# A change to a kernel

A Trainium2 kernel in raw Bass. Each change is traced through the code before it is run; then its result is given, and at the end why.

## The inputs

From the reference program:

~~~python
D_MODEL = 1024
BATCH = 1
SEQ = 256
DEPTH = 2
MEM_LEN = 256
HEAD_DIM = 64
ROPE_THETA = 10000.0
NORM_EPS = 1e-6
BLOCK = 128
SWA_HEADS = 8
SWA_KV_HEADS = 2
SWA_WINDOW = 128
MLA_HEADS = 8
MLA_Q_RANK = 384
MLA_KV_RANK = 256
MLA_NOPE_DIM = 64
MLA_ROPE_DIM = 32
MLA_V_DIM = 64
A_Q = SWA_HEADS * HEAD_DIM
A_KV = SWA_KV_HEADS * HEAD_DIM
EVEN_IN = A_Q + 2 * A_KV + MLA_Q_RANK + MLA_KV_RANK + MLA_ROPE_DIM
EVEN_SPLITS = [A_Q, A_Q + A_KV, A_Q + 2 * A_KV, A_Q + 2 * A_KV + MLA_Q_RANK,
               A_Q + 2 * A_KV + MLA_Q_RANK + MLA_KV_RANK]
EVEN_OUT = SWA_HEADS * HEAD_DIM + MLA_HEADS * MLA_V_DIM
DIL_HEADS = D_MODEL // HEAD_DIM
DIL_PATTERNS = ((128, 1), (512, 4), (2048, 16))
X_HEADS = 4
X_HEAD_DIM = 128
FFN_HIDDEN = -(-8 * D_MODEL // (3 * 256)) * 256
GRID_W = 64
CTX_LEN = 256
EPS = 1e-6
POOL_WINDOWS = (2, 4, 8, 16)
POOL_GROUPS = 4
POOL_GROUP_DIM = D_MODEL // 16
POOL_WIDTH = POOL_GROUPS * POOL_GROUP_DIM
SGU_CHUNK = 128
SGU_HEADS = 4
NA_KH = 8
def setup_inputs(seed=0):
    out = dict(first_inputs(seed))
    for name, value in second_inputs(seed + 1).items():
        if name != "x":
            out[name + "_2"] = value
    return out
def setup_inputs(seed=0):
    import zlib
    import numpy as np
    out = dict(_drawn_inputs(seed))
    spreads = {}
    factors = {'l0_mix_norm': 8.0,
     'l0_sinks': 7.463,
     'l0_q_norm': 8.0,
     'l0_kv_norm': 8.0,
     'l0_x_norm': 8.0,
     'l0_mem_norm': 8.0,
     'l0_ffn_norm': 6.231,
     'l1_mix_norm': 8.0,
     'l1_x_norm': 8.0,
     'l1_mem_norm': 8.0,
     'l1_ffn_norm': 6.571,
     'ctx_2': 21.48,
     'pool_scale_2': 2.708,
     'na_rpb_2': 7.528,
     'c_ctx_2': 8.0}
    for name, (base, spread) in spreads.items():
        noise = np.random.default_rng([zlib.crc32(name.encode()), seed]).standard_normal(out[name].shape)
        drawn = base * np.exp(spread * noise) if base else spread * noise
        out[name] = jnp.asarray(drawn.astype(out[name].dtype))
    for name, factor in factors.items():
        out[name] = (out[name] * factor).astype(out[name].dtype)
    return out
~~~

## The kernel

This version passes the check below. Parts that the changes do not touch are left out, as marked.

~~~python
from contextlib import ExitStack
import numpy as np
import concourse.bass as bass
from concourse import mybir
F32 = mybir.dt.float32
F32R = mybir.dt.float32r
I32 = mybir.dt.int32
ACT = mybir.ActivationFunctionType
ALU = mybir.AluOpType
AX = mybir.AxisListType
P = 128
D = 1024
KD = D // P
S = 256
# ... lines 15 to 20 left out
BANK = 512
SLOT = 2048
NRAW = 2
# ... lines 24 to 40 left out
        for name, rows in vecs:
# ... lines 42 to 107 left out
def build(nc, A, out):
    vcol = vec_columns()
    ctx = ExitStack()
    with ctx:
        def sb(name, shape, dt=F32):
            return ctx.enter_context(nc.sbuf_tensor(name, shape, dt))
        def sem(name):
            return ctx.enter_context(nc.semaphore(name))
        XC = sb("resid", [P, KD, 2 * S])
        AT = sb("normed", [P, 2, KD, 2 * S], F32R)
        HR = sb("inner", [P, 2, 4096], F32R)
        RAW = sb("raw", [P, NRAW, SLOT])
        WH = sb("w_high", [P, NSPLIT, SLOT], F32R)
        WL = sb("w_low", [P, NSPLIT, SLOT], F32R)
        WK = sb("work", [P, 6400])
        BIAS = sb("bias", [P, NB, NA_H, S])
# ... lines 124 to 126 left out
        SM = sb("scores", [P, 3, BANK])
# ... lines 128 to 131 left out
        MODC = sb("mod", [P, 96, 2])
        MGAIN = sb("mgain", [P, 2, KD, 2])
        SILC = sb("silc", [P, KD, 32])
# ... lines 135 to 138 left out
        PSACC = [ctx.enter_context(nc.psum_tensor(f"acc{i}", [P, BANK], F32)) for i in range(4)]
        PSS = [ctx.enter_context(nc.psum_tensor(f"pss{i}", [P, BANK], F32)) for i in range(2)]
        PST = ctx.enter_context(nc.psum_tensor("pst", [P, BANK], F32))
        PSO = ctx.enter_context(nc.psum_tensor("pso", [P, BANK], F32))
        SKEW = nc.dram_tensor("skew", [2, 120, 64, 127], F32, kind="Internal").ap()
        def const(name, rows=P):
            lo, hi = CONST_COLS[name]
            return CST[0:rows, lo:hi]
        ident, ones = const("ident"), const("ones")
        def view(t, base, shape, p0=0, p1=P):
            n = 1
            for x in t.shape[1:]:
                n *= x
            dims, step = [], 1
            for k in reversed(shape):
                dims.insert(0, [step, k])
                step *= k
            assert base + step <= n
            return bass.AP(tensor=t[:].tensor, offset=p0 * n + base, ap=[[n, p1 - p0]] + dims)
        def wk(base, *shape, **kw):
            return view(WK, base, shape, **kw)
        class Pair:
            def __init__(self, high, low):
                self.high, self.low = high, low
# ... lines 163 to 168 left out
        at_pair = Pair(AT[:, 0], AT[:, 1])
# ... lines 170 to 192 left out
        vs = wk(2048, 4, S)
        pool_a = wk(3072, NB, 4, S)
# ... lines 195 to 201 stand in the diff
        wpool = view(MASK, 1024, (2, P))
        ot = hr(0, 8, S)
# ... lines 204 to 208 left out
        order = []
        def kp(w):
            return w.rearrange("(k p) n -> p k n", p=P)
        def part(src, base, n, at=0):
            return (base, n, at, src)
        def unit(*parts, words=SLOT, split=True):
            order.append((split, words, parts))
        def full(w, cols=256):
            kt = w.shape[0] // P
# ... lines 218 to 221 left out
        def modulation(n):
# ... lines 223 to 229 stand in the diff
            n = FFN2 // P * T // 2048
# ... lines 231 to 244 left out
        unit(part(kp(A["l0_w_ukv"]), 0, 1024))
        for l in range(2):
# ... lines 247 to 275 stand in the diff
                unit(part(w[:, :, c:c + 256], 0, 256))
            for b, (name, kt) in enumerate(BR):
# ... lines 278 to 282 left out
            for kind, c in ffn2_turns(T):
# ... lines 284 to 289 stand in the diff
                        unit(part(kp(A["w_ff2_2"][l])[:, tiles * c:tiles * (c + 1), m:m + cols], 0, cols))
# ... lines 291 to 301 left out
        slot_of, landed, total = {}, {}, [0] * NRAW
# ... lines 303 to 307 left out
        def two_blocks(q, k, scale, mask, v, dst, dv, h, sink=None):
# ... lines 309 to 313 left out
        swa_tasks = [two_blocks(halves(q_t(4, S), h, 0, S), swa_k[64 * (h % 2):64 * (h % 2) + 64, h // 4, :],
                                64 ** -0.5, swa, [va[:, b, 64 * (h // 4):64 * (h // 4) + 64] for b in range(NB)],
                                ot.tiles(h // 2, h // 2 + 1), 64, h, sink=h) for h in range(SWA_H)]
        mla_tasks = [two_blocks(mq[0:96, h, :], mk[0:96, h, :], 96 ** -0.5, causal,
                                [mv[:, b, 64 * h:64 * h + 64] for b in range(NB)],
                                ot.tiles(4 + h // 2, 5 + h // 2), 64, h) for h in range(MLA_H)]
        dil_tasks = [two_blocks(halves(q_t(8, S), h, 0, S), halves(k_t(8, S), h, 0, S), 64 ** -0.5, dil,
                                [v_dil[:, b, 64 * h:64 * h + 64] for b in range(NB)],
                                ot.tiles(h // 2, h // 2 + 1), 64, h) for h in range(DIL_H)]
        x_tasks = [two_blocks(q_t(4, S)[:, h, :], k_t(4, S)[:, h, :], 128 ** -0.5, None,
                              [v_x[:, b, P * h:P * h + P] for b in range(NB)], ot.tiles(h, h + 1), P, h)
                   for h in range(X_H)]
        def na_tasks(l):
            T = 2 * S if l == 0 else S
            q, k = q_t(4, T), k_t(4, 2 * S)
            tasks = [dict(q=[halves(q, h, P * b, P * b + P)],
# ... lines 330 to 332 left out
                          dst=ot_na(T).tiles(h // 2, h // 2 + 1).tokens(0, S) if h % 2 and b else None)
# ... lines 334 to 339 left out
        first_in = sem("first_in")
        x_in, mem_in, ctx_in = sem("x_in"), sem("mem_in"), sem("ctx_in")
        masks_in = sem("masks_in")
        angles = sem("angles")
        w_full = [sem(f"w_full{i}") for i in range(NRAW)]
# ... lines 345 to 350 stand in the diff
        chain = {e: sem("chain_" + e) for e in ("act", "dve", "pool")}
        sq_done = sem("sq_done")
        val_done = sem("val_done")
        high_done = sem("high_done")
        stored = sem("stored")
# ... lines 356 to 366 left out
        o_full = sem("o_full")
        o_free = sem("o_free")
# ... lines 369 to 371 left out
        skew_w = sem("skew_w")
        bias_in = sem("bias_in")
        sgu_in = sem("sgu_in")
        b2_in = sem("b2_in")
        pad_zero = sem("pad_zero")
# ... lines 377 to 382 stand in the diff
            per = BANK // T
            return [list(range(i, min(i + per, m))) for i in range(0, m, per)]
        def arrive(eng):
            eng.drain().then_inc(phase, 1)
# ... lines 387 to 407 left out
        def mem_chunks():
            return chunks(at_pair.tokens(S, 2 * S), KD, S)
# ... lines 410 to 416 stand in the diff
                fence(pe, st)
# ... lines 418 to 428 left out
            def bank():
                g = st["acc"]
                st["acc"] += 1
                if g >= 4:
                    pe.wait_ge(acc_free[g % 4], g // 4)
                return PSACC[g % 4]
# ... lines 435 to 466 left out
            def project(n, src, T=S, ready=None, m=2, kt=KD):
                for i in range(n):
                    turned(grid(take(kt, m * P), kt, m * P), [P * j for j in range(m)], src, kt, T, ready=ready)
                    used()
            def values(n, src=None, blocks=(0, 1), ready=None):
                for i in range(n):
# ... lines 473 to 512 stand in the diff
                for k in range(nt):
                    st["sq"] += 1
                    pe.wait_ge(sq_done, st["sq"])
                    ins = mm(b[:, 0:T], ones, sq[:, k, 0:T], start=k == 0, stop=k == nt - 1)
                ins.then_inc(acc_full, 1)
            def rotate(raw, rot, name):
                first_rotated[name] = st["acc"]
                for r in raw:
                    b = bank()
                    p0, n = r.start_partition(), r.shape[0]
                    for j in range(r.shape[1]):
# ... lines 524 to 533 stand in the diff
                        pe.wait_ge(s_free, i - 1)
                    at = 0
                    for q, keys in zip(t["q"], t["keys"]):
                        for k in keys:
# ... lines 538 to 550 stand in the diff
                        pe.wait_ge(t_copied, i)
                    for q in range(t["nq"]):
                        for kb in range(t["kb"]):
                            at = (t["kb"] * q + kb) * P
# ... lines 555 to 560 stand in the diff
                    lo, dv, c = t["out"]
                    n = P * t["nq"]
                    for kb in range(t["kb"]):
                        ins = mm(PSO[lo:lo + dv, c:c + n], t["v"][kb], PT[:, i % 2, n * kb:n * kb + n],
                                 start=kb == 0, stop=kb == t["kb"] - 1)
                    ins.then_inc(o_full, 1)
# ... lines 567 to 574 stand in the diff
                st["store"] += -(-KD // per)
# ... lines 576 to 595 left out
# ... lines 596 to 602 stand in the diff
                    project(1, at_pair, ready=ready)
# ... lines 604 to 631 left out
                    for t in range(NB):
                        c = slice(P * t, P * t + P)
                        b = bank()
                        product(b[:].rearrange("p (h d) -> p h d", h=8),
                                [((ckvn.high[:, k, c], ckvn.low[:, k, c]), (heads(wh, k), heads(wl, k)))
                                 for k in range(2)]).then_inc(acc_full, 1)
                    used()
# ... lines 639 to 655 stand in the diff
                project(1, at_pair.tokens(S, 2 * S))
# ... lines 657 to 693 stand in the diff
# ... lines 694 to 743 left out
                ready = by_tile(T)
                project(4, at_pair, T, ready=ready)
                mean_square(sq2 if T == 2 * S else sq1, KD, T)
# ... lines 747 to 755 stand in the diff
# ... lines 756 to 760 left out
            for t in range(NB):
                for j in range(2):
# ... lines 763 to 765 left out
                    ins.then_inc(acc_full, 1)
            assert st["unit"] == len(order)
        @block.gpsimd
        def _(pool):
# ... lines 770 to 785 stand in the diff
# ... lines 786 to 788 left out
            def attention(tasks):
                for t in tasks:
                    i = st["task"]
                    pool.wait_ge(inv_done, i + 1)
                    p = SM[:, i % 3, 0:S]
# ... lines 794 to 799 stand in the diff
                                      ap=[[126, 64], [15 * 64 * 127, NA_H], [1, 64]])
                        dst = BIAS[64 * (r % 2):64 * (r % 2) + 64, r // 2, :, 64 * i:64 * i + 64]
                        pool.dma_start(dst, src).then_inc(bias_in, 16)
                pool.wait_ge(bias_in, 16 * 16 * (l + 1))
                win = const("window")
# ... lines 805 to 811 stand in the diff
            rope(mla_raw, cos_mla, first_rotated["mla"])
            go()
# ... lines 814 to 819 stand in the diff
            attention(dil_tasks)
# ... lines 821 to 823 left out
            for l in range(2):
# ... lines 825 to 831 left out
                attention(na_tasks(l))
# ... lines 833 to 839 stand in the diff
# ... lines 840 to 848 left out
            def bank():
                g = st["acc"]
                st["acc"] += 1
                act.wait_ge(acc_full, g + 1)
                return PSACC[g % 4], acc_free[g % 4]
            def split(n=1):
                for _ in range(n):
                    s = st["split"]
                    if s >= len(split_ids):
                        return
                    st["split"] += 1
                    u = split_ids[s]
                    act.wait_ge(w_full[slot_of[u]], landed[u])
                    if s >= NSPLIT:
                        act.wait_ge(*split_free[s - NSPLIT])
                    nw = order[u][1]
                    nc.scalar.activation(WH[:, s % NSPLIT, 0:nw], RAW[:, slot_of[u], 0:nw], ACT.Copy)\
                        .then_inc(w_high, 1)
            def copy_out(dst, src=lambda b: b[:, 0:BANK]):
                b, free = bank()
                nc.scalar.activation(dst, src(b), ACT.Copy).then_inc(free, 1)
            def residual(n):
                st["res"] = list(range(st["acc"], st["acc"] + n))
                st["acc"] += n
# ... lines 873 to 882 left out
            def tmp_like(i, d):
                return view(TMP, BANK * (i % 2), tuple(d.shape[1:]))
# ... lines 885 to 897 left out
            def attention(tasks):
                first = st["task"]
                def probs(j):
                    act.wait_ge(t_full, j + 1)
                    if j >= 2:
                        act.wait_ge(o_full, j - 1)
                    nc.scalar.activation(PT[:, j % 2, :], PST[:], ACT.Copy).then_inc(t_copied, 1)
                def output(j):
                    d = tasks[j - first]["dst"]
                    if d is not None:
                        st["lot"] += 1
                        highs([d], ready=(o_free, st["lot"]))
                for t in tasks:
                    i = st["task"]
                    act.wait_ge(max_done, i + 1)
                    n = BANK // t["nq"]
                    for j in range(t["nq"]):
                        s = SM[:, i % 3, n * j:n * j + n]
                        ins = nc.scalar.activation(s, s, ACT.Exp, bias=STAT[:, i % 3, j:j + 1],
                                                   accum_out=STAT[:, i % 3, 4 + j:5 + j])
                    if t["sink"] is not None:
                        ins = nc.scalar.activation(STAT[:, i % 3, 2:4], STAT[:, i % 3, 0:2], ACT.Exp,
                                                   bias=SINK[:, 0, t["sink"]:t["sink"] + 1])
                    ins.then_inc(exp_done, 1)
                    if i > first:
                        probs(i - 1)
                    if i > first + 2:
                        output(i - 3)
                    st["task"] += 1
# ... lines 927 to 939 stand in the diff
# ... lines 940 to 947 left out
            st["res"] = mem_banks
# ... lines 949 to 958 stand in the diff
                    copy_out(swa_raw[0], shape2)
# ... lines 960 to 1001 left out
# ... lines 1002 to 1007 stand in the diff
# ... lines 1008 to 1011 left out
# ... lines 1012 to 1018 stand in the diff
                first = st["res"]
# ... lines 1020 to 1034 left out
                for i in range(2):
                    copy_out(q_t(4, S)[:, 2 * i:2 * i + 2, :], shape2)
# ... lines 1037 to 1059 stand in the diff
                                act.wait_ge(stored, st["store"])
                            nc.scalar.activation(SM[:, i % 2, :], b[:], ACT.Silu).then_inc(free, 1)
                            st["sig"] += 1
                            split()
# ... lines 1064 to 1087 stand in the diff
                for g in range(4):
                    lo = 64 * (g % 2)
                    act.dma_start(wpool[lo:lo + 64, g // 2, lo:lo + 64], A["w_pool_2"][l, g]).then_inc(b2_in, 16)
                act.dma_start(sgu_b, A["sgu_b_2"][l:l + 1].rearrange("o h p -> o (h p)")).then_inc(b2_in, 16)
# ... lines 1092 to 1153 left out
                for kind, c in ffn2_turns(T):
                    if kind == "in":
                        for m in range(0, tiles, 2):
                            for n in banks(2, T):
                                b, free = bank()
                                g, i = st["acc"] - 1, st["sig"]
                                if m or c or n[0]:
                                    act.wait_ge(stored, st["store"])
                                nc.scalar.activation(SM[:, i % 2, :], b[:], ACT.Relu).then_inc(relu_done, 1)
                                st["sig"] += 1
# ... lines 1164 to 1169 stand in the diff
            squares(XC, sq1, KD, S, res=True)
# ... lines 1171 to 1175 left out
            act.drain().then_inc(chain["act"], 1)
            act.wait_ge(chain["act"], 2)
            act.dma_start(out[0].rearrange("(b p) d -> p b d", p=P), out_nat).then_inc(out_sem, 16)
            act.wait_ge(out_sem, 16)
            assert st["split"] == len(split_ids)
        @block.vector
        def _(dve):
            st = {"phase": 0, "chain": 0, "acc": 0, "task": 0, "rot": 0, "sig": 0, "split": 0, "store": 0, "mod": 0,
                  "relu": 0}
            go = lambda: fence(dve, st)
            V = nc.vector
            pending = []
            def link(ins):
                st["chain"] += 1
                ins.then_inc(chain["dve"], 1)
                dve.wait_ge(chain["dve"], st["chain"])
            def bank():
                g = st["acc"]
                st["acc"] += 1
                dve.wait_ge(acc_full, g + 1)
                return PSACC[g % 4], acc_free[g % 4]
            def own(free):
                dve.wait_ge(free, (st["acc"] - 1) // 4 + 1)
            def split(n=1):
                for _ in range(n):
                    s = st["split"]
                    if s >= len(split_ids):
                        return
                    st["split"] += 1
                    u = split_ids[s]
                    dve.wait_ge(w_high, s + 1)
                    nw = order[u][1]
                    V.tensor_tensor(WL[:, s % NSPLIT, 0:nw], RAW[:, slot_of[u], 0:nw],
                                    WH[:, s % NSPLIT, 0:nw].bitcast(F32), ALU.subtract).then_inc(w_low, 1)
                    raw_free[u] = (w_low, s + 1)
            def tmp_like(i, d):
                return view(TMP, BANK * (i % 2), tuple(d.shape[1:]))
            def low():
                i, d = pending.pop(0)
                dve.wait_ge(high_done, i + 1)
                V.tensor_tensor(d.low, tmp_like(i, d.low), d.high.bitcast(F32), ALU.subtract).then_inc(stored, 1)
# ... lines 1217 to 1277 left out
            def memory(l, lo=0, hi=4):
                gain = vcol[f"l{l}_mem_norm"]
                for n, d in list(enumerate(mem_chunks()))[lo:hi]:
# ... lines 1281 to 1284 left out
                        ins = V.tensor_scalar(t[:, j, :], memn[:, k, :], VEC[:, gain + k:gain + k + 1], None, ALU.mult)
# ... lines 1286 to 1292 stand in the diff
                four = lambda a: a.rearrange("p (j c) -> p j c", c=4)
                for s in range(2):
                    cols = b[:].rearrange("p (c j r) -> p j c r", c=4, r=32)[:, 0:n // 2, :, s]
                    ins = V.tensor_tensor(four(MODC[:, m:m + 2 * n, s]), cols, four(VEC[:, bm:bm + 2 * n]), ALU.add)
                ins.then_inc(free, 1)
                st["mod"] += n
# ... lines 1299 to 1330 left out
            def attention(tasks):
                first = st["task"]
# ... lines 1333 to 1342 left out
                def output(i):
                    t = tasks[i - first]
                    if t["dst"] is not None:
                        dve.wait_ge(o_full, i + 1)
                        n = room()
# ... lines 1348 to 1355 stand in the diff
                    if i >= 3:
# ... lines 1357 to 1372 left out
                        ins = V.tensor_scalar(nmax, nmax, SINK[:, 1, h:h + 1], None, ALU.min)
# ... lines 1374 to 1386 stand in the diff
            link(V.tensor_copy(posf, TMP[:, 0, 0:S].bitcast(I32)))
# ... lines 1388 to 1405 left out
            split(NSPLIT)
# ... lines 1407 to 1413 stand in the diff
                    split()
# ... lines 1415 to 1432 left out
                else:
                    split(12)
                    st["acc"] += 12
                    go()
# ... lines 1437 to 1448 stand in the diff
                split(4)
# ... lines 1450 to 1465 stand in the diff
                        for m in range(0, tiles, 2):
# ... lines 1467 to 1473 left out
                            V.tensor_tensor(TMP[:, i % 2, :], SM[:, st["sig"] % 2, :], b[:], ALU.mult).then_inc(free, 1)
                            st["sig"] += 1
# ... lines 1476 to 1488 stand in the diff
                for which in range(2):
                    gcol = vcol[f"norm{which + 1}_g_2"] + 8 * l
                    for s in range(2):
                        m = 48 * l + 24 * which + 8
# ... lines 1493 to 1503 stand in the diff
                nb = T // P
# ... lines 1505 to 1566 left out
                for kind, c in ffn2_turns(T):
                    if kind == "in":
                        for m in range(0, tiles, 2):
                            for n in banks(2, T):
# ... lines 1571 to 1574 left out
                                V.tensor_tensor(TMP[:, i % 2, :], SM[:, st["sig"] % 2, :], b[:], ALU.mult)\
                                    .then_inc(free, 1)
                                st["sig"] += 1
# ... lines 1578 to 1583 stand in the diff
# ... lines 1584 to 1591 left out
        def _(sp):
            for at, i in enumerate(landing):
                if at >= NRAW:
                    sp.wait_ge(*raw_free[landing[at - NRAW]])
                for base, n, col, src in order[i][2]:
                    kt = src.shape[1]
# ... lines 1598 to 1619 left out
~~~

## The check

Each version is built for the chip and then run in the instruction-level simulator with its race detector on. The run must end, and the outputs must be finite and agree with the reference within bounds. A version can fail by a data race, a semaphore race, a deadlock, NaN or inf, wrong values, a read of memory that it has not written, or a refusal by the build. The simulator fills memory that was never written with NaN and refuses most reads of bytes that still belong to an earlier tile.

## Change 1, to the kernel above

~~~diff
--- before.py
+++ after.py
@@ -195,7 +195,7 @@
         po = wk(5120, 2, 2 * S)
         y_t = lambda T: wk(0, KD, T)
         out_nat, out_t = wk(0, NB, D), wk(2048, KD, S)
-        lines = view(SM, 0, (2, 127), p1=120)
+        lines = wk(0, 2, 127, p1=120)
         sgu_b = SM[0:1, 0, :]
         sgu_t = view(MASK, 0, (4, P))
         raw_sgu = view(MASK, 512, (4, P))
@@ -223,7 +223,7 @@
             for l, c in mod_units[len(mod_used):len(mod_used) + n]:
                 unit(part(kp(A["w_mod_2"][l])[:, :, c:c + 256], 0, 256), split=False)
                 mod_used.append(1)
-        MOD_SWA, MOD_X, MOD_FFN, MOD_MIX, MOD_DIL, MOD_FINAL, MOD_POOL = 8, 4, 4, 8, 8, 4, 4
+        MODS = 8
         FFN_CHUNKS = [(0, 8), (8, 8), (16, 6)]
         ffn_turns = [("in", 0), ("in", 1), ("out", 0), ("in", 2), ("out", 1), ("out", 2)]
         def ffn2_turns(T):
@@ -247,29 +247,26 @@
             n = f"l{l}_"
             if l:
                 full(A["l1_w_qkv"])
-            modulation(MOD_DIL if l else MOD_SWA)
+            modulation(MODS)
             full(A[n + "w_out"])
             full(A[n + "w_xkv"])
             full(A[n + "w_xq"])
-            modulation(MOD_X)
             full(A[n + "w_xo"], 512)
-            modulation(MOD_FFN)
             for kind, c in ffn_turns:
                 first, tiles = FFN_CHUNKS[c]
                 if kind == "in":
                     for m in range(first, first + tiles, 2):
                         for name in ("w_gate", "w_up"):
                             unit(part(kp(A[n + name])[:, :, P * m:P * m + 256], 0, 256))
+                        if c < 2:
+                            modulation(1)
                 else:
                     for m in range(0, D, 256):
                         unit(part(kp(A[n + "w_down"])[:, first:first + tiles, m:m + 256], 0, 256), words=tiles * 256)
-            modulation(MOD_FINAL if l else MOD_MIX)
         BR = (("w_pool_out_2", 2), ("w_sgu_out_2", 2), ("w_attn_out_2", 4))
         for l in range(2):
             T = 2 * S if l == 0 else S
             w = kp(A["w_in_2"][l])
-            if l == 0:
-                modulation(MOD_POOL)
             for c in range(0, 768, 256):
                 unit(part(w[:, :, c:c + 256], 0, 256))
             for c in range(768, 2304, 256):
@@ -284,6 +281,8 @@
                 if kind == "in":
                     for m in range(P * tiles * c, P * tiles * (c + 1), 256):
                         unit(part(kp(A["w_ff1_2"][l])[:, :, m:m + 256], 0, 256))
+                        if l == 0:
+                            modulation(1)
                 else:
                     cols = SLOT // tiles
                     for m in range(0, D, cols):
@@ -345,6 +344,7 @@
         w_high = sem("w_high_done")
         w_low = sem("w_low_done")
         w_free = sem("w_free")
+        rows_copied = sem("rows_copied")
         acc_full = sem("acc_full")
         acc_free = [sem(f"acc_free{i}") for i in range(4)]
         phase = sem("phase")
@@ -377,6 +377,7 @@
         out_sem = sem("out_sem")
         split_free = {}
         first_rotated = {}
+        ffn_split = []
         raw_free = {}
         block = ctx.enter_context(nc.Block())
         def banks(m, T):
@@ -410,7 +411,8 @@
         FIRST = 4
         @block.tensor
         def _(pe):
-            st = {"phase": 0, "acc": 0, "unit": 0, "split": 0, "task": 0, "sq": 0, "lot": 0, "freed": 0, "store": 0}
+            st = {"phase": 0, "acc": 0, "unit": 0, "split": 0, "task": 0, "sq": 0, "lot": 0, "freed": 0, "store": 0,
+                  "lots": 0}
             mm = nc.tensor.matmul
             waited = [0]
             def go():
@@ -473,40 +475,28 @@
                     straight(grid(take(KD, 256), KD, 256), 256, src or at_pair, KD, list(blocks), ready)
                     used()
             class Modulation:
-                def __init__(self, n):
-                    assert n % 2 == 0 and n <= 8
-                    self.n, self.i, self.b = n, 0, bank() if n else None
-                def step(self, n=1):
-                    for _ in range(min(n, self.n - self.i)):
-                        u = st["unit"]
-                        assert not order[u][0]
-                        st["unit"] += 1
-                        pe.wait_ge(w_full[slot_of[u]], landed[u])
-                        w = RAW[:, slot_of[u], :].rearrange("p (k n) -> p k n", k=KD)
-                        r, c = 32 * (self.i // 2), 256 * (self.i % 2)
-                        for k in range(KD):
-                            ins = mm(self.b[r:r + 32, c:c + 256], SILC[:, k, :], w[:, k, :],
-                                     start=k == 0, stop=k == KD - 1)
-                        self.i += 1
-                        if self.i < self.n:
-                            ins.then_inc(w_free, 1)
-                            st["freed"] += 1
-                            raw_free[u] = (w_free, st["freed"])
-                        else:
-                            ins.then_inc(acc_full, 1)
-                            raw_free[u] = (acc_full, st["acc"])
-                            st["mod_bank"] = st["acc"] - 1
-                def end(self):
-                    self.step(self.n)
-            def modulation(n):
-                Modulation(n).end()
-            def modulation_columns(n):
-                g, rows = st["mod_bank"], 16 * n
-                pe.wait_ge(acc_free[g % 4], g // 4 + 1)
+                def __init__(self, b):
+                    self.i, self.b = 0, b
+                def step(self):
+                    u = st["unit"]
+                    assert not order[u][0] and self.i < MODS
+                    st["unit"] += 1
+                    pe.wait_ge(w_full[slot_of[u]], landed[u])
+                    w = RAW[:, slot_of[u], :].rearrange("p (k n) -> p k n", k=KD)
+                    r, c = 32 * (self.i // 2), 256 * (self.i % 2)
+                    for k in range(KD):
+                        ins = mm(self.b[r:r + 32, c:c + 256], SILC[:, k, :], w[:, k, :],
+                                 start=k == 0, stop=k == KD - 1)
+                    self.i += 1
+                    ins.then_inc(w_free, 1)
+                    st["freed"] += 1
+                    raw_free[u] = (w_free, st["freed"])
+            def modulation_columns():
+                st["lots"] += 1
+                pe.wait_ge(rows_copied, st["lots"])
                 b = bank()
                 for c in range(4):
-                    ins = nc.tensor.transpose(b[:, P * c:P * c + rows], SM[0:rows, 2, P * c:P * c + P],
-                                              ident[0:rows, 0:rows])
+                    ins = nc.tensor.transpose(b[:, P * c:P * c + P], SM[:, 2, P * c:P * c + P], ident)
                 ins.then_inc(acc_full, 1)
             def mean_square(sq, nt, T):
                 b = bank()
@@ -524,10 +514,9 @@
                         ins = mm(b[p0:p0 + n, S * j:S * j + S], rot[p0:p0 + n, p0:p0 + n], r[:, j, :],
                                  start=True, stop=True)
                     ins.then_inc(acc_full, 1)
-            def attention(tasks, nmod=0):
+            def attention(tasks, mod=None):
                 first = st["task"]
                 last = first + len(tasks)
-                mod = Modulation(nmod)
                 def scores(i):
                     t = tasks[i - first]
                     if i >= 2:
@@ -538,13 +527,8 @@
                             ins = mm(PSS[i % 2][:, at:at + S], q, k, start=True, stop=True)
                             at += S
                     ins.then_inc(s_full, 1)
-                scores(first)
-                scores(first + 1)
-                for i in range(first, last):
+                def turn(i):
                     t = tasks[i - first]
-                    if i + 2 < last:
-                        scores(i + 2)
-                    mod.step()
                     pe.wait_ge(p_done, i + 1)
                     pe.wait_ge(p_done_dve, i + 1)
                     if i >= 1:
@@ -555,6 +539,8 @@
                             to = (t["nq"] * kb + q) * P
                             ins = nc.tensor.transpose(PST[:, to:to + P], SM[:, i % 3, at:at + P], ident)
                     ins.then_inc(t_full, 1)
+                def output(i):
+                    t = tasks[i - first]
                     pe.wait_ge(t_copied, i + 1)
                     if st["lot"] > 0 and (i == first or tasks[i - first - 1]["dst"] is not None):
                         pe.wait_ge(o_free, st["lot"])
@@ -567,8 +553,17 @@
                     if t["dst"] is not None:
                         st["lot"] += 1
                         st["store"] += 1
-                if nmod:
-                    mod.end()
+                scores(first)
+                scores(first + 1)
+                for i in range(first, last):
+                    if i + 2 < last:
+                        scores(i + 2)
+                    if mod and (i - first) % (len(tasks) // MODS) == 0:
+                        mod.step()
+                    turn(i)
+                    if i > first:
+                        output(i - 1)
+                output(last - 1)
                 st["task"] = last
             def by_tile(T):
                 base, per = st["store"], BANK // T
@@ -596,7 +591,6 @@
             for l in range(2):
                 if l:
                     mean_square(sq1, KD, S)
-                    modulation_columns(MOD_MIX)
                 ready = by_tile(S)
                 st["store"] += 4
                 if l == 0:
@@ -639,17 +633,17 @@
                     go()
                     rotate(mla_raw, const("rot_mla"), "mla")
                     go()
-                    attention(swa_tasks + mla_tasks, MOD_SWA)
+                    attention(swa_tasks + mla_tasks, Modulation(PSACC[(st["acc"] + 3) % 4]))
                 else:
                     project(8, at_pair, ready=ready)
                     values(4)
                     go()
                     rotate(dil_raw, const("rot64"), "dil")
                     go()
-                    attention(dil_tasks, MOD_DIL)
+                    attention(dil_tasks, Modulation(PSACC[(st["acc"] + 3) % 4]))
                 need(st["store"])
                 project(1, ot)
-                modulation_columns(MOD_DIL if l else MOD_SWA)
+                modulation_columns()
                 project(3, ot)
                 project(1, at_pair.tokens(S, 2 * S))
                 mean_square(sq1, KD, S)
@@ -657,37 +651,34 @@
                 values(2, blocks=(2, 3))
                 project(2, at_pair, ready=by_tile(S))
                 go()
-                attention(x_tasks, MOD_X)
+                attention(x_tasks)
                 need(st["store"])
-                project(1, ot, m=4, kt=4)
-                modulation_columns(MOD_X)
-                project(1, ot, m=4, kt=4)
-                modulation(MOD_FFN)
+                project(2, ot, m=4, kt=4)
                 mean_square(sq1, KD, S)
-                modulation_columns(MOD_FFN)
                 ready = by_tile(S)
                 done = {}
+                mod = Modulation(PSO)
+                ffn_split.append(st["split"])
                 for kind, c in ffn_turns:
                     tiles = FFN_CHUNKS[c][1]
                     if kind == "in":
-                        project(tiles, at_pair, ready=ready)
+                        for m in range(0, tiles, 2):
+                            project(2, at_pair, ready=ready)
+                            if c < 2:
+                                mod.step()
+                            elif m == 0:
+                                modulation_columns()
                         st["store"] += tiles // 2
                         done[c] = st["store"]
                     else:
                         need(done[c])
                         project(4, hidden(c, S), kt=tiles)
-                modulation(MOD_FINAL if l else MOD_MIX)
             mean_square(sq1, KD, S)
-            modulation_columns(MOD_FINAL)
             go()
             for l in range(2):
                 T = 2 * S if l == 0 else S
                 blocks = list(range(T // P))
-                if l == 0:
-                    modulation(MOD_POOL)
                 mean_square(sq2, KD, 2 * S)
-                if l == 0:
-                    modulation_columns(MOD_POOL)
                 ready = by_tile(2 * S)
                 values(1, blocks=blocks, ready=ready)
                 project(1, at_pair, T)
@@ -747,9 +738,17 @@
                 ready = by_tile(T)
                 tiles = 2048 // T
                 done = {}
+                mod = Modulation(PSO)
                 for kind, c in ffn2_turns(T):
                     if kind == "in":
-                        project(tiles // 2, at_pair, T, ready=ready)
+                        for m in range(tiles // 2):
+                            project(1, at_pair, T, ready=ready)
+                            if l == 0:
+                                if mod.i == MODS:
+                                    mod = Modulation(PSS[0])
+                                mod.step()
+                        if l == 0 and mod.i == MODS:
+                            modulation_columns()
                         st["store"] += tiles * T // BANK
                         done[c] = st["store"]
                     else:
@@ -770,16 +769,20 @@
             st = {"phase": 0, "rot": 0, "task": 0, "acc": 0}
             go = lambda: fence(pool, st)
             nc.gpsimd.memset(EPSC[:], EPS).then_inc(pad_zero, 1)
-            nc.gpsimd.memset(lines, 0.0).then_inc(pad_zero, 1)
             nc.gpsimd.memset(SILC[:], 0.0).then_inc(pad_zero, 1)
-            pool.wait_ge(pad_zero, 3)
-            for l in range(2):
-                pool.dma_start(lines[:, l, 48:79],
-                               A["na_rpb_2"][l].rearrange("h r c -> (h r) c")).then_inc(skew_w, 16)
-            pool.wait_ge(skew_w, 32)
-            for l in range(2):
-                src = bass.AP(tensor=SM[:].tensor, offset=127 * l, ap=[[3 * BANK, 120], [0, 64], [1, 127]])
-                pool.dma_start(SKEW[l], src).then_inc(skew_w, 16)
+            def skew():
+                pool.wait_ge(o_full, st["task"])
+                nc.gpsimd.memset(lines, 0.0).then_inc(pad_zero, 1)
+                pool.wait_ge(pad_zero, 3)
+                for l in range(2):
+                    pool.dma_start(lines[:, l, 48:79],
+                                   A["na_rpb_2"][l].rearrange("h r c -> (h r) c")).then_inc(skew_w, 16)
+                pool.wait_ge(skew_w, 32)
+                for i in range(16):
+                    pool.wait_ge(w_low, ffn_split[0] + 2 * i)
+                    l, j = i // 8, i % 8
+                    src = bass.AP(tensor=WK[:].tensor, offset=127 * l, ap=[[6400, 120], [0, 8], [1, 127]])
+                    pool.dma_start(SKEW[l][:, 8 * j:8 * j + 8, :], src).then_inc(skew_w, 16)
             def rope(raw, cosv, acc):
                 for i, r in enumerate(raw):
                     pool.wait_ge(acc_full, acc + i + 1)
@@ -794,6 +797,8 @@
                     nc.gpsimd.tensor_scalar(p, p, STAT[:, i % 3, 6:7], None, ALU.mult).then_inc(p_done, 1)
                     st["task"] += 1
             def bias(l):
+                if l == 0:
+                    pool.wait_ge(skew_w, 16 * 18)
                 for r in range(4):
                     for i in range(4):
                         src = bass.AP(tensor=SKEW.tensor, offset=(l * 120 + i + 7 - r) * 64 * 127 + 63,
@@ -805,7 +810,6 @@
                 every = bass.AP(tensor=win.tensor, offset=win.offset, ap=[list(win.ap[0]), [0, NB * NA_H], [1, S]])
                 flat = view(BIAS, 0, (NB * NA_H, S))
                 nc.gpsimd.tensor_tensor(flat, flat, every, ALU.add)
-            pool.wait_ge(skew_w, 64)
             go()
             rope(swa_raw, cos64, first_rotated["swa"])
             go()
@@ -814,6 +818,7 @@
             attention(swa_tasks + mla_tasks)
             go()
             attention(x_tasks)
+            skew()
             go()
             rope(dil_raw, cos64, first_rotated["dil"])
             go()
@@ -833,7 +838,8 @@
             go()
         @block.scalar
         def _(act):
-            st = {"phase": 0, "chain": 0, "acc": 0, "task": 0, "sig": 0, "split": 0, "store": 0, "res": [], "lot": 0}
+            st = {"phase": 0, "chain": 0, "acc": 0, "task": 0, "sig": 0, "split": 0, "store": 0, "res": [], "lot": 0,
+                  "mods": 0}
             go = lambda: fence(act, st)
             for done, src, dst in (
                     (first_in, bass.AP(tensor=A["positions"].tensor, offset=0, ap=[[0, P], [1, S]]),
@@ -927,13 +933,15 @@
                 probs(st["task"] - 1)
                 for j in range(max(first, st["task"] - 3), st["task"]):
                     output(j)
-            def modulation_rows(n):
-                copy_out(SM[0:16 * n, 2, :], lambda b: b[0:16 * n, :])
+            def modulation_rows(b):
+                st["mods"] += MODS
+                act.wait_ge(w_free, st["mods"])
+                nc.scalar.activation(SM[:, 2, :], b[:], ACT.Copy).then_inc(rows_copied, 1)
             def turned_in(dst):
                 st["res"] = list(range(st["acc"], st["acc"] + 4))
                 for j in range(4):
                     copy_out(dst[:, 2 * j:2 * j + 2, :], shape2)
-            act.wait_ge(pad_zero, 3)
+            act.wait_ge(pad_zero, 2)
             b, free = bank()
             nc.scalar.activation(VEC[:, 0:117], b[:, 0:117], ACT.Copy)
             nc.scalar.activation(VEC[:, 128:244], b[:, 128:244], ACT.Copy).then_inc(free, 1)
@@ -949,10 +957,8 @@
             squares(memt, sq1, KD, S, res=True)
             for l in range(2):
                 if l:
-                    modulation_rows(MOD_MIX)
                     squares(XC, sq1, KD, S, res=True)
                     root(KD, S)
-                    st["acc"] += 1
                     highs(chunks(at_pair.tokens(0, S), KD, S))
                     highs(mem_chunks())
                 if l == 0:
@@ -1002,6 +1008,7 @@
                     go()
                     attention(swa_tasks + mla_tasks)
                 else:
+                    act.wait_ge(skew_w, 16 * 18)
                     for dst in dil_raw:
                         copy_out(dst, shape2)
                         split()
@@ -1012,7 +1019,7 @@
                     st["acc"] += 8
                     go()
                     attention(dil_tasks)
-                modulation_rows(MOD_DIL if l else MOD_SWA)
+                modulation_rows(PSACC[(st["acc"] + 3) % 4])
                 residual(1)
                 split()
                 st["acc"] += 1
@@ -1037,23 +1044,17 @@
                     split()
                 go()
                 attention(x_tasks)
-                modulation_rows(MOD_X)
-                residual(2)
-                split()
-                st["acc"] += 1
-                first = st["res"]
-                residual(2)
-                split()
-                st["res"] = first + st["res"]
+                residual(4)
+                split(2)
                 squares(XC, sq1, KD, S, res=True)
-                modulation_rows(MOD_FFN)
                 root(KD, S)
-                st["acc"] += 1
                 highs(chunks(at_pair.tokens(0, S), KD, S))
                 for kind, c in ffn_turns:
                     tiles = FFN_CHUNKS[c][1]
                     if kind == "in":
                         for m in range(0, tiles, 2):
+                            if c == 2 and m == 2:
+                                st["acc"] += 1
                             b, free = bank()
                             i, g = st["sig"], st["acc"]
                             if m or c:
@@ -1064,24 +1065,21 @@
                             st["acc"] += 1
                             highs([hidden(c, S).tiles(m, m + 2)], ready=(acc_free[g % 4], g // 4 + 1))
                             split()
+                            if (c, m) == (1, 6):
+                                modulation_rows(PSO)
                     else:
                         residual(4)
                         split(4)
-            modulation_rows(MOD_FINAL)
             squares(XC, sq1, KD, S, res=True)
             root(KD, S)
-            st["acc"] += 1
             go()
             for l in range(2):
                 T = 2 * S if l == 0 else S
                 if l == 0:
                     squares(XC, sq2, KD, 2 * S)
-                    modulation_rows(MOD_POOL)
                 else:
                     squares(XC, sq2, KD, 2 * S, res=True)
                 root(KD, 2 * S)
-                if l == 0:
-                    st["acc"] += 1
                 highs(chunks(at_pair, KD, 2 * S))
                 act.dma_start(raw_sgu, A["sgu_w_2"][l].rearrange("h p q -> p h q")).then_inc(sgu_in, 16)
                 act.wait_ge(pad_zero, 4 + l)
@@ -1164,6 +1162,9 @@
                                 highs([hidden(c, T).tiles(m + n[0], m + n[-1] + 1)],
                                       ready=(acc_free[g % 4], g // 4 + 1))
                             split()
+                        if l == 0 and c % 4 == 3:
+                            modulation_rows(PSS[0] if c == 7 else PSO)
+                            st["acc"] += 1
                     else:
                         residual(8 * T // BANK)
                         split(D * tiles // SLOT)
@@ -1286,7 +1287,8 @@
                     ins.then_inc(val_done, 1)
                     pending.append((i, d))
                 flush()
-            def modulation(n):
+            def modulation():
+                n = MODS
                 b, free = bank()
                 m = 2 * st["mod"]
                 bm = vcol["b_mod_2"] + m
@@ -1348,8 +1350,6 @@
                         V.tensor_copy(tmp_like(n, t["dst"].high), PSO[:, 0:S].rearrange("p (a n) -> p a n", a=1))\
                             .then_inc(o_free, 1)
                         pending.append((n, t["dst"]))
-                    elif pending:
-                        low()
                 for t in tasks:
                     i = st["task"]
                     dve.wait_ge(s_full, i + 1)
@@ -1374,13 +1374,13 @@
                     ins.then_inc(max_done, 1)
                     if i > first:
                         inverse(i - 1)
-                    if i > first + 1:
-                        output(i - 2)
+                    if i > first + 2:
+                        output(i - 3)
                     st["task"] += 1
                 n = st["task"]
                 inverse(n - 1)
-                output(n - 2)
-                output(n - 1)
+                for i in range(n - 3, n):
+                    output(i)
                 flush()
             dve.wait_ge(first_in, 16 * FIRST)
             posf, turns = SM[:, 1, 0:S], SM[:, 1, S:2 * S]
@@ -1407,7 +1407,6 @@
             for l in range(2):
                 norm(XC, chunks(at_pair.tokens(0, S), KD, S), S, vcol[f"l{l}_mix_norm"])
                 if l:
-                    modulation(MOD_MIX)
                     memory(1)
                 if l == 0:
                     st["acc"] += 8 + 1
@@ -1437,12 +1436,11 @@
                     rope(dil_raw, sin64)
                     go()
                     attention(dil_tasks)
-                st["acc"] += 1
                 for m in banks(8, S):
                     residual_bank(m, None, S)
                     split()
                     if m[0] == 0:
-                        modulation(MOD_DIL if l else MOD_SWA)
+                        modulation()
                 st["acc"] += 1
                 split()
                 norm(XC, chunks(at_pair.tokens(0, S), KD, S), S, vcol[f"l{l}_x_norm"], halfway=split)
@@ -1450,16 +1448,11 @@
                 st["acc"] += 3 + 2
                 go()
                 attention(x_tasks)
-                st["acc"] += 1
                 for i in range(2):
                     for m in banks(8, S)[2 * i:2 * i + 2]:
                         residual_bank(m, None, S)
                     split()
-                    if i == 0:
-                        modulation(MOD_X)
-                st["acc"] += 1
                 norm(XC, chunks(at_pair.tokens(0, S), KD, S), S, vcol[f"l{l}_ffn_norm"])
-                modulation(MOD_FFN)
                 for kind, c in ffn_turns:
                     tiles = FFN_CHUNKS[c][1]
                     if kind == "in":
@@ -1476,13 +1469,13 @@
                             pending.append((i, d))
                             flush()
                             split()
+                            if (c, m) == (2, 0):
+                                modulation()
                     else:
                         for m in banks(8, S):
                             residual_bank(m, None, S)
                             split()
-                st["acc"] += 1
             plain_norm(XC, XC[:, :, 0:S], vcol["final_norm"])
-            modulation(MOD_FINAL)
             go()
             for l in range(2):
                 T = 2 * S if l == 0 else S
@@ -1493,11 +1486,7 @@
                         ins = V.scalar_tensor_tensor(MGAIN[:, which, :, s], MODC[:, m:m + 8, s],
                                                      1.0, VEC[:, gcol:gcol + 8], ALU.add, ALU.mult)
                         link(ins)
-                if l == 0:
-                    st["acc"] += 1
                 mod_norm(l, 0, 2 * S)
-                if l == 0:
-                    modulation(MOD_POOL)
                 split(3)
                 st["acc"] += 2 * T // BANK + len(banks(2, T)) + 2 * T // BANK + 1
                 go()
@@ -1578,6 +1567,8 @@
                                 pending.append((i, hidden(c, T).tiles(m + n[0], m + n[-1] + 1)))
                                 flush()
                             split()
+                        if l == 0 and c % 4 == 3:
+                            modulation()
                     else:
                         nu = D * tiles // SLOT
                         nbk = 8 * T // BANK
~~~

### Trace

**Step 1, the hunks in order.**
- `lines` moves from SM to WK words 0..253, partitions 0..119.
- `MODS = 8` replaces the varied lot sizes. Modulation units move into the attentions, FFN chunks 0 and 1, and `w_ff1_2` for l=0.
- New semaphore `rows_copied`, new list `ffn_split`.
- PE: `Modulation(b)` takes a bank: `PSACC[(acc+3)%4]`, PSO or PSS[0]. Every step increments `w_free`. `modulation_columns` waits `rows_copied` and transposes SM[:, 2].
- PE attention: `output(i-1)` now follows `turn(i)`.
- Pool: `skew()` runs after the x attention, its 16 DMAs paced by `w_low`; `bias(0)` waits 288.
- ACT: `modulation_rows(b)` waits `w_free`; `pad_zero` 3 becomes 2; `skew_w` 288 before `dil_raw`.
- DVE: `output(i-3)`; the `elif pending: low()` branch is gone; `acc` skips are gone; `modulation()` calls move.

**Step 2, do the units add up?** Old lots: 8+4+4+8, then 8+4+4+4+4, giving 48. New: 8 per attention (16), 4+4 per FFN (16), and FFN2 at l=0. There T=512 gives `tiles = 2048 // T` = 4 and two units per chunk. ACT's `c == 7` implies 8 chunks, so 16. Total 48, six lots. DVE `m = 2 * st["mod"]` gives 0, 16, ..., 80, ending at 96 = MODC width. Four lots precede layer-0 MGAIN, which reads up to 24+8+8 = 40 of 64 written. Layer 1 reads 48..95 after lots five and six. Order within FFN is gate, up, mod; PE does `project(2)`, `step`. FFN2 order is unit, mod; PE does `project(1)`, `step`. They match.

**Step 3, the attention bank.** Take acc=A. The bank is (A-1)%4, last used by rotate, whose consumers finish before the `go()` preceding attention. 16 tasks with `len(tasks) // MODS` = 2 step at 0, 2, ..., 14: eight steps, i=7 writing rows 96..127, columns 256..511. All 128 rows are written before the full-bank copy. Each group finishes before another begins in its quadrant, so `start` clearing bits harms nothing.
Afterwards project uses A, columns A+1, project A+2, A+3. A+3 is the modulation bank, but `pe.wait_ge(rows_copied, st["lots"])` precedes it. ACT's `residual(1)`, `acc += 1` and DVE's `modulation()` after m[0]==0 give the same numbering.

**Step 4, could ACT copy rows early?** `st["mods"] += MODS` waits w_free 8, 16, ... The visible increments are one per step, and matmuls finish in order. Whether `used()` also touches `w_free` lies in left-out lines; no printed line shows it. The next lot starts after `rows_copied`, so the copied bank is not being written.

**Step 5, SM[:, 2].** In attention it is a score slot. ACT's last `probs` waits for the last `t_full`, so every transpose has read its slot before the rows copy. FFN uses SM[:, i % 2] only. The next x attention's DVE write follows `s_full`, later in PE order than the columns transposes. No overlap.

**Step 6, PSO and PSS[0].** PSO's last readers are DVE copies; `need(st["store"])` follows stores that come after those copies. FFN steps: 4 in chunk 0, 4 in chunk 1; ACT copies at (1,6), after the eighth. PE columns come after the first `project(2)` of chunk 2. ACT skips one bank at m=2, DVE takes it after (2,0): equal. In FFN2, mod.i is 8 after c=3 and c=7; both consumers act on `c % 4 == 3`. PSS[0] is copied before any later scores because PE waited `rows_copied`.

**Step 7, can weight slots deadlock?** NRAW=2; the landing order is not printed. Assume unit order and NSPLIT=2. In FFN2, ACT after a_k splits a_(k+2), whose landing needs M_(k+1) freed. PE reaches that after project a_(k+1), which needs banks of a_(k-1), freed by DVE without that split. It progresses. With NSPLIT=4 ACT would block on M_(k+3), needing banks not freed. The SBUF tensors printed take about 145 KiB besides the splits, and each split slot costs 16 KiB over WH and WL. Four would reach 209 KiB before the unprinted tensors, over the roughly 208 KiB usable, so four is excluded in that order. In FFN, g_(m+1) needs M_m, which needs only g_m and u_m, already split.

**Step 8, attention order.** PE trip i: scores(i+2), turn(i), output(i-1). turn(i) needs inverse(i), issued at DVE trip i+1 on scores already issued at PE trip i-1. DVE trip i+1 ends with output(i-2), whose `o_full` comes from PE trip i-1. PE output(j) at trip j+1 needs the copy for j-1, at DVE trip j+2; scores(j+2) were issued at PE trip j. ACT probs(i) waits `o_full` i-1, i.e. output(i-2), at PE trip i-1. First trip: no output. Last: `output(last - 1)`. For four x tasks DVE emits output(0) at i=3 and 1..3 at the tail; ACT matches.

**Step 9, does dropping `low()` overwrite TMP?** x tasks all have a destination and already relied on `room()` alone, and `flush()` remains. The drain still happens.

**Step 10, skew.** `pool.wait_ge(o_full, st["task"])` is 20. The memset makes pad_zero 3, and the DMAs wait for it. Two loads reach 32, all of both. Sixteen stores reach 32+256 = 288 = 16*18, which ACT and `bias(0)` await. Pacing reaches ffn_split+30; FFN has 22+12 = 34 split units, so it is met without Pool. `ffn_split` is filled in the PE block, traced earlier. Source [120],[0,8],[1,127] matches SKEW[l][:, 8j:8j+8, :]; partition step 6400 is WK's row. The repeat is on the source, which the Trainium skill's DMA page permits.

**Step 11, who else uses WK 0..253 meanwhile?** x operands are consumed by `o_full`. `dil_raw` waits 288. FFN traffic printed uses SM, TMP, hidden and XC. The placement of `sq1` and `memn` is left out, so an overlap cannot be shown. ACT's pad_zero 2 covers EPSC and SILC, both before the third increment.

**Step 12, forecast.** No fault follows from the printed lines. The riskiest new access is the WK memset beside FFN, closed for the known operands by `pool.wait_ge(o_full, st["task"])` and `act.wait_ge(skew_w, 16 * 18)`; the unseen `sq1` placement leaves some doubt. A pass is expected.

Verdict before the run: it passes the check (chance of passing: 73 in 100).

### Result

The version passed the check.

## Why change 1 passed

A near version failed with a data race:

~~~text
PsumBankConflict: PSUM bank conflict (core 0): DVE READ(pso) and the earlier PE WRITE(pso) both use PSUM bank 7, partitions 0-31, and nothing orders them: the earlier instruction is PE instruction #604 and engine DVE is only synchronized with PE instructions through #596.
Prior Instruction I-759 :  PE Matmult out=[dt.float32@pso_set+256:[[512, 64], [1, 256]]] in=[dt.float32@probs_t_set+256:[[1024, 128], [1, 256]], dt.float32@work_set+1664:[[6400, 128], [1, 64]]] start_tensor_calc=False stop_tensor_calc=True tile_size=(128, 64) tile_position=(0, 0)  update:S[o_full]++1
[cut]
~~~

From that version to this one (the hunks that bear on the fault; 3 others are left out):

~~~diff
--- before.py
+++ after.py
@@ -543,8 +543,7 @@
                     t = tasks[i - first]
                     pe.wait_ge(t_copied, i + 1)
-                    if st["lot"] > 1 and (i == first or tasks[i - first - 1]["dst"] is not None):
-                        pe.wait_ge(o_free, st["lot"] - 1)
+                    if st["lot"] > 0 and (i == first or tasks[i - first - 1]["dst"] is not None):
+                        pe.wait_ge(o_free, st["lot"])
                     lo, dv, c = t["out"]
-                    c += S * (st["lot"] % 2)
                     n = P * t["nq"]
                     for kb in range(t["kb"]):
@@ -1184,5 +1183,5 @@
         def _(dve):
             st = {"phase": 0, "chain": 0, "acc": 0, "task": 0, "rot": 0, "sig": 0, "split": 0, "store": 0, "mod": 0,
-                  "relu": 0, "lot": 0, "added": 0}
+                  "relu": 0}
             go = lambda: fence(dve, st)
             V = nc.vector
@@ -1349,7 +1348,5 @@
                         dve.wait_ge(o_full, i + 1)
                         n = room()
-                        c = S * (st["lot"] % 2)
-                        st["lot"] += 1
-                        V.tensor_copy(tmp_like(n, t["dst"].high), PSO[:, c:c + S].rearrange("p (a n) -> p a n", a=1))\
+                        V.tensor_copy(tmp_like(n, t["dst"].high), PSO[:, 0:S].rearrange("p (a n) -> p a n", a=1))\
                             .then_inc(o_free, 1)
                         pending.append((n, t["dst"]))
~~~

Attention output is the fragile place, because PE accumulates in PSO while DVE copies PSO out. The change issues `output(i-1)` after `turn(i)` and moves the DVE copy back to `output(i - 3)`, so more PE work can run ahead of a copy. After a task with a `dst`, PE still runs `pe.wait_ge(o_free, st["lot"])` before its next attention output into PSO. Every copy of the lots issued so far must therefore have finished.

The near version waited only for `st["lot"] - 1` and alternated columns with `c += S * (st["lot"] % 2)`, mirrored by DVE's `PSO[:, c:c + S]`. One copy could then be outstanding while PE wrote the other half. The message shows this: PE #604 writes `pso_set+256`, while DVE is synchronized only through #596. The two column halves share bank 7, and the conflict covers partitions 0-31.

The deciding rule is in the message and in the Trainium skill's PSUM page: two engines must be ordered per bank and quadrant, not per address. The DVE instruction is not printed; it is likely the copy of the preceding lot.

On a chip. No chip run of this version is shown, and a pass in the simulator leaves that open.

The trace in hindsight. The forecast was right. Steps 6 and 8 came closest: step 8 placed "the copy for j-1" before PE's `output(j)`, but only to rule out a deadlock. No step quoted the `o_free` wait or tested PSO for a bank conflict inside attention.

Step 3 is false at "project A+2, A+3": `project(3, ot)` takes three banks, A+2 to A+4. The numbering conclusion stands.

Step 7 is also off by one under its own assumption of unit order. The loader runs `sp.wait_ge(*raw_free[landing[at - NRAW]])` with NRAW = 2, so in FFN2 the landing of a_(k+2) needs M_k and a_(k+1) freed, not M_(k+1), and with four split slots the wait would be on M_(k+2), not M_(k+3). In FFN it is u_(m+1), not g_(m+1), that needs M_m freed. The true waits are weaker, so the finding of progress with two split slots stands, but the deadlock claimed for four is not shown.

Steps 4, 7 and 11 rested partly on left-out lines: `used()`, the landing order, and the placement of `sq1` and `memn`. The pass settles, for the simulator, the doubts about early row copies, weight-slot deadlock and WK overlap.

To carry over. When a change shifts PSUM writes against another engine's copy-out, check that the wait before the next write covers every outstanding copy from that bank and quadrant; disjoint columns do not separate them.
